# A change to a kernel

A Trainium2 kernel in Tile. Each change is traced through the code before it is run; then its result is given, and at the end why.

## The inputs

From the reference program:

~~~python
D_MODEL = 1024
BATCH = 1
SEQ = 2048
DEPTH = 2
N_EVEN = (DEPTH + 1) // 2
N_ODD = DEPTH // 2
NSA_HEADS = 8
NSA_KV_HEADS = 2
NSA_GROUP = NSA_HEADS // NSA_KV_HEADS
NSA_HEAD_DIM = 64
NSA_WIDTH = NSA_HEADS * NSA_HEAD_DIM
NSA_KV_WIDTH = NSA_KV_HEADS * NSA_HEAD_DIM
CMP_BLOCK = 32
CMP_STRIDE = 16
SLC_BLOCK = 64
SLC_TOPK = 8
WINDOW = 512
Q_BLOCK = 128
FORCE_BONUS = 1e4
NEG_INF = -1e30
SGU_GROUPS = 8
SGU_GROUP_DIM = 64
SGU_WIDTH = SGU_GROUPS * SGU_GROUP_DIM
SGU_CHUNK = 128
CONV_WIDTH = D_MODEL
CONV_KERNEL = 31
RMS_EPS = 1e-6
LN_EPS = 1e-5
EVEN_SPLIT_SIZES = (NSA_WIDTH, NSA_KV_WIDTH, NSA_KV_WIDTH, NSA_KV_WIDTH, NSA_KV_WIDTH,
                    NSA_KV_WIDTH, NSA_KV_WIDTH, 3 * NSA_HEADS, NSA_WIDTH,
                    SGU_WIDTH, SGU_WIDTH, SGU_WIDTH)
EVEN_IN_WIDTH = sum(EVEN_SPLIT_SIZES)
EVEN_MIX_WIDTH = NSA_WIDTH + SGU_WIDTH
kernel_name = "nsa_sgu_conformer_hybrid"
_first_inputs = setup_inputs
_narrow_inputs = setup_inputs
~~~

The reference program's inputs, by name, type and shape:

~~~text
x: float32 [1, 2048, 1024]
norm_pre: float32 [2, 1024]
norm_post: float32 [2, 1024]
even_w_in: float32 [1, 1024, 3352]
even_cmp_k_pe: float32 [1, 32, 64]
even_cmp_k_w1: float32 [1, 2048, 64]
even_cmp_k_w2: float32 [1, 64, 64]
even_cmp_v_pe: float32 [1, 32, 64]
even_cmp_v_w1: float32 [1, 2048, 64]
even_cmp_v_w2: float32 [1, 64, 64]
even_sgu_ln_g: float32 [1, 512]
even_sgu_ln_b: float32 [1, 512]
even_sgu_w: float32 [1, 8, 128, 128]
even_sgu_b: float32 [1, 8, 128]
even_w_out: float32 [1, 1024, 1024]
odd_w_in: float32 [1, 1024, 3072]
odd_dw_w: float32 [1, 31, 1024]
odd_dw_b: float32 [1, 1024]
odd_ln_g: float32 [1, 1024]
odd_ln_b: float32 [1, 1024]
odd_w_out: float32 [1, 1024, 1024]
~~~

## The kernel

This version passes the check below. Parts that the changes do not touch are left out, as marked.

~~~python
from contextlib import ExitStack
import concourse.bass as bass
import concourse.tile as tile
from concourse import mybir
from concourse.masks import make_identity
from concourse._compat import with_exitstack
F32 = mybir.dt.float32
F32R = mybir.dt.float32r
I32 = mybir.dt.int32
BF16 = mybir.dt.bfloat16
AF = mybir.ActivationFunctionType
ALU = mybir.AluOpType
AX = mybir.AxisListType
PSUM = bass.MemoryType.PSUM
DRAM = bass.MemoryType.DRAM
P = 128
S = 2048
D = 1024
KT = D // P
NT = S // P
HALF = 1024
NEG = -1e30
LOWEST = -3e38
PICKED = 1e30
TAPS = 31
RMS_EPS = 1e-6
LN_EPS = 1e-5
# ... lines 28 to 33 stand in the diff
        cuts[-2] = cuts[-1] - (cuts[-1] - cuts[-3]) // 2
    return list(zip(cuts, cuts[1:]))
class Halves:
    def __init__(self, parts):
        self.parts = parts
    def __getitem__(self, i):
        p, k, *rest = i
        return self.parts[k // 4][(p, k % 4, *rest)]
def merge(a, na, b, nb):
    ia = ib = 0
    while a is not None or b is not None:
        if b is None or (a is not None and ia * nb <= ib * na):
            if next(a, merge) is merge:
                a = None
            ia += 1
        else:
            if next(b, merge) is merge:
                b = None
            ib += 1
class Trunk:
    def __init__(self, ctx, tc, args):
        self.tc, self.nc, self.a, self.ctx = tc, tc.nc, args, ctx
        self.n = 0
        self.turns = 0
    def name(self, s):
        self.n += 1
        return f"{s}_{self.n}"
    def pool(self, ctx, name, bufs=1, space=None, side=None):
        kw = {} if space is None else {"space": space}
        if space is not DRAM:
            kw["reuse_waits"] = "tile"
        if side:
            kw["side"] = side
        return ctx.enter_context(self.tc.tile_pool(name=name, bufs=bufs, **kw))
    def tile(self, pool, shape, dt, tag, bufs=None):
        kw = {} if bufs is None else {"bufs": bufs}
        return pool.tile(shape, dt, name=self.name(tag), tag=tag, **kw)
    def split(self, hi, lo, src, hi_eng, lo_eng):
        if hi_eng is self.nc.scalar:
            self.nc.scalar.copy(hi, src)
        else:
            hi_eng.tensor_copy(hi, src)
        lo_eng.tensor_tensor(lo, src, hi.bitcast(F32), ALU.subtract)
    def rstd(self, pool, out, mean_sq, eps):
        v = self.nc.vector
        shape = list(out.shape)
        x = self.tile(pool, shape, F32, "rs_x", 2)
        i = self.tile(pool, shape, I32, "rs_i", 2)
        t = self.tile(pool, shape, F32, "rs_t", 2)
        v.tensor_scalar(x, mean_sq, eps, None, ALU.add)
        v.tensor_scalar(i, x.bitcast(I32), 1, None, ALU.logical_shift_right)
        v.tensor_scalar(out.bitcast(I32), i, -1, 0x5F3759DF, ALU.mult, ALU.add)
        v.tensor_scalar(x, x, -0.5, None, ALU.mult)
        for _ in range(3):
            v.tensor_tensor(t, out, out, ALU.mult)
            v.tensor_tensor(t, t, x, ALU.mult)
            v.scalar_tensor_tensor(out, t, 1.5, out, ALU.add, ALU.mult)
    def load_w(self, pool, pieces):
        nc = self.nc
        n = sum(p.shape[1] for p in pieces)
        raw = self.tile(pool, [P, KT, n], F32, "wraw", 1)
        o = 0
        for p in pieces:
            w = p.shape[1]
            nc.sync.dma_start(raw[:, :, o:o + w], p.rearrange("(k p) n -> p k n", p=P))
            o += w
        hi = self.tile(pool, [P, KT, n], F32R, "whi")
        lo = self.tile(pool, [P, KT, n], F32R, "wlo")
        self.split(hi, lo, raw, nc.scalar, nc.gpsimd)
        return hi, lo
    def dense_T(self, w, c0, hs):
        nc = self.nc
        whi, wlo = w
        outs = []
        for hhi, hlo in hs:
            o = self.tile(self.ps, [P, 512], F32, "A")
            for k in range(KT):
                wk = slice(c0, c0 + P)
                nc.tensor.matmul(o, whi[:, k, wk], hhi[:, k], start=(k == 0), stop=False)
                nc.tensor.matmul(o, whi[:, k, wk], hlo[:, k], start=False, stop=False)
                nc.tensor.matmul(o, wlo[:, k, wk], hhi[:, k], start=False, stop=(k == KT - 1))
            outs.append(o)
        return outs
    def dense_N(self, out, h, t0, w, c0, n):
        nc = self.nc
        whi, wlo = w
        hhi, hlo = h
        for k in range(KT):
            nc.tensor.matmul(out, hhi[:, k, t0:t0 + P], whi[:, k, c0:c0 + n],
                             start=(k == 0), stop=False)
            nc.tensor.matmul(out, hhi[:, k, t0:t0 + P], wlo[:, k, c0:c0 + n],
                             start=False, stop=False)
            nc.tensor.matmul(out, hlo[:, k, t0:t0 + P], whi[:, k, c0:c0 + n],
                             start=False, stop=(k == KT - 1))
    def load_rows(self, pool, rows, tags=None, tag="xin", bufs=4, pair_bufs=1):
# ... lines 129 to 135 stand in the diff
                x = pair[:, j % 2]
            self.nc.sync.dma_start(x, r)
            xs.append(x)
        return xs
    def normed_T(self, pool, xs, g, bufs, tags=("hhi", "hlo")):
        nc = self.nc
        n = 2 * KT // len(tags)
        parts = [self.tile(pool, [P, n, 512], F32R, t, bufs) for t in tags]
        hhi, hlo = parts if len(tags) == 2 else (Halves(parts[0:2]), Halves(parts[2:4]))
        ss = self.tile(pool, [P, 4], F32, "nss", 2)
        rs = self.tile(pool, [P, 4], F32, "nrs", 2)
        for j, x in enumerate(xs):
            junk = self.tile(pool, [P, D], BF16, "junk")
            nc.scalar.activation(junk, x, AF.Square, scale=1.0 / 32, accum_out=ss[:, j:j + 1])
        self.rstd(pool, rs, ss, RMS_EPS)
        for j, x in enumerate(xs):
            nc.vector.tensor_scalar(x, x, rs[:, j:j + 1], None, ALU.mult)
        for k in range(KT):
            pt = self.tile(self.ps, [P, 512], F32, "T", 2)
            for j in range(4):
                nc.tensor.transpose(pt[:, P * j:P * j + P], xs[j][:, P * k:P * k + P], self.ident)
            nc.scalar.activation(hhi[:, k], pt, AF.Copy, scale=g[:, k:k + 1])
            nc.vector.scalar_tensor_tensor(hlo[:, k], pt, g[:, k:k + 1], hhi[:, k].bitcast(F32),
                                           ALU.mult, ALU.subtract)
        return hhi, hlo
    def setup(self):
        nc, a = self.nc, self.a
        c = self.c = self.pool(self.ctx, "const")
        dr = self.dr = self.pool(self.ctx, "spill", 1, DRAM)
        self.q_d = dr.tile([2, 512, S], F32, name="q_d", tag="q_d")
        self.ksw_d = dr.tile([2, 256, S], F32, name="ksw_d", tag="ksw_d")
        self.vsw_d = dr.tile([S, 4, P], F32, name="vsw_d", tag="vsw_d")
        self.kvc_d = dr.tile([256, S], F32, name="kvc_d", tag="kvc_d")
# ... lines 169 to 182 stand in the diff
            self.nc.sync.dma_start(self.gpre[:, l], self.a["norm_pre"][l].rearrange("(k p) -> p k", p=P))
    def setup_sgu(self, pool):
        nc, a = self.nc, self.a
        wn = self.tile(pool, [P, D], F32, "xin", 4).rearrange("p (g j) -> p g j", g=8)
        nc.sync.dma_start(wn, a["even_sgu_w"][0].rearrange("g i j -> i g j"))
        nc.gpsimd.affine_select(out=wn, in_=wn, pattern=[[0, 8], [-1, P]], compare_op=ALU.is_ge,
                                fill=0.0, base=0, channel_multiplier=1)
        self.sw_hi = pool.tile([P, 8, P], F32R, name="sw_hi", tag="sw_hi")
        self.sw_lo = pool.tile([P, 8, P], F32R, name="sw_lo", tag="sw_lo")
        for q in range(2):
            pt = self.tile(self.ps, [P, 512], F32, "T", 2)
            for g in range(4):
                nc.tensor.transpose(pt[:, P * g:P * g + P], wn[:, 4 * q + g], self.ident)
            v = lambda t: t[:, 4 * q:4 * q + 4].rearrange("p g i -> p (g i)")
            self.split(v(self.sw_hi), v(self.sw_lo), pt, nc.scalar, nc.vector)
        self.sb = pool.tile([P, 8], F32, name="sb", tag="sb")
        nc.sync.dma_start(self.sb, a["even_sgu_b"][0].rearrange("g i -> i g"))
        self.sg = pool.tile([P, 2, 512], F32, name="sg", tag="sg")
        nc.sync.dma_start(self.sg[:, 0], a["even_sgu_ln_g"][0:1].partition_broadcast(P) if False
                          else a["even_sgu_ln_g"][0:1, :].to_broadcast([P, 512]))
        nc.sync.dma_start(self.sg[:, 1], a["even_sgu_ln_b"][0:1, :].to_broadcast([P, 512]))
    def project(self, half):
        nc, a = self.nc, self.a
        W = a["even_w_in"][0]
        t0 = half * HALF
        hp = self.hp
        col = lambda c0, n: W[:, c0:c0 + n]
        rows = lambda s: [a["x"][0, r:r + P, :] for r in range(s, s + 512, P)]
        x0 = self.load_rows(hp, rows(t0))
        wv = [self.load_w(self.wp, [col(C_V, 256)])]
        x1 = self.load_rows(hp, rows(t0 + 512), ("vhi", "vlo"))
        if half == 0:
            self.load_gpre()
        hs = [self.normed_T(hp, x, self.gpre[:, 0], 2) for x in (x0, x1)]
        if half == 0:
            self.setup_sgu(hp)
        def plain_T(w, c0, dst):
            for c, o in enumerate(self.dense_T(w, c0, hs)):
                st = self.tile(hp, [P, 512], F32, "stage", 4)
                nc.scalar.copy(st, o)
                nc.sync.dma_start(dst[:, t0 + 512 * c:t0 + 512 * c + 512], st)
        def split_T(w, c0, dst, f, scale):
            for c, o in enumerate(self.dense_T(w, c0, hs)):
                hi = self.tile(hp, [P, 512], F32R, "sthi", 2)
                lo = self.tile(hp, [P, 512], F32R, "stlo", 2)
                s = slice(t0 + 512 * c, t0 + 512 * c + 512)
                nc.scalar.mul(hi, o, scale)
                nc.vector.scalar_tensor_tensor(lo, o, scale, hi.bitcast(F32), ALU.mult, ALU.subtract)
                nc.sync.dma_start(dst[0, f:f + P, s], hi.bitcast(F32))
                nc.sync.dma_start(dst[1, f:f + P, s], lo.bitcast(F32))
        gvs = [self.tile(hp, [P, 4, 512], F32, "gv", 2) for _ in range(2)]
        wv.append(self.load_w(self.wp, [col(C_V + 256, 256)]))
        for i, w in enumerate(wv):
            for t in range(8):
                o = self.tile(self.ps, [P, 512], F32, "A")
                self.dense_N(o[:, :256], hs[t // 4], P * (t % 4), w, 0, 256)
                nc.scalar.activation(gvs[t // 4][:, t % 4, 256 * i:256 * i + 256], o[:, :256],
                                     AF.Gelu_apprx_tanh)
        w = self.load_w(self.wp, [col(C_KC, 256)])
# ... lines 242 to 244 left out
        for c in range(2):
# ... lines 246 to 248 left out
            rs = self.tile(hp, [P, 4], F32, "brs", 2)
            for t in range(4):
                st = self.tile(hp, [P, 6], F32, "bst", 2)
                nc.vector.bn_stats(st, gvs[c][:, t])
                nc.vector.bn_aggr(mv[:, t], st)
            self.rstd(hp, rs, mv[:, :, 1], LN_EPS)
            for t in range(4):
                v = gvs[c][:, t]
                nc.vector.tensor_scalar(v, v, mv[:, t, 0:1], rs[:, t:t + 1], ALU.subtract, ALU.mult)
                nc.vector.tensor_tensor(v, v, self.sg[:, 0], ALU.mult)
                nc.vector.tensor_tensor(v, v, self.sg[:, 1], ALU.add)
                self.split(vhi[:, t], vlo[:, t], v, nc.scalar, nc.vector)
            halves.append((vhi, vlo))
            if c == 0:
                w = self.load_w(self.wp, [col(C_KS, P), col(C_KW, P)])
                for ty in range(2):
                    split_T(w, P * ty, self.ksw_d, P * ty, 1.0)
            for g in range(8):
                o = self.tile(self.ps, [P, 512], F32, "A")
                for n, (wt, vt) in enumerate(((self.sw_hi, vhi), (self.sw_hi, vlo), (self.sw_lo, vhi))):
                    nc.tensor.matmul(o[:, :256], wt[:, g], vt[:, :, 64 * g:64 * g + 64],
                                     start=(n == 0), stop=(n == 2))
                nc.vector.tensor_scalar(gvs[c][:, :, 64 * g:64 * g + 64],
                                        o[:, :256].rearrange("p (n d) -> p n d", d=64),
                                        self.sb[:, g:g + 1], 0.5, ALU.add, ALU.mult)
        w = self.load_w(self.wp, [col(C_VS, P), col(C_VW, P + 24)])
        for t in range(8):
            o = self.tile(self.ps, [P, 512], F32, "A")
            self.dense_N(o[:, :280], hs[t // 4], P * (t % 4), w, 0, 280)
            kt = half * 8 + t
            st = self.tile(hp, [P, 4, P], F32R, "vstage", 2)
            self.split(st[:, :, 0:64], st[:, :, 64:128], o[:, :256].rearrange("p (y d) -> p y d", d=64),
                       nc.scalar, nc.vector)
            nc.sync.dma_start(self.vsw_d[P * kt:P * kt + P], st.bitcast(F32))
            nc.scalar.activation(self.gates[:, kt], o[:, 256:280], AF.Tanh, scale=0.5)
            nc.vector.tensor_scalar(self.gates[:, kt], self.gates[:, kt], 1.0, 0.25, ALU.add, ALU.mult)
        comp = self.compress(hp) if half == 1 else iter(())
# ... lines 286 to 292 left out
        for i in range(4):
# ... lines 294 to 297 left out
            for c, o in enumerate(self.dense_T(wu, P * (i % 2), hs)):
                st = self.tile(hp, [P, 512], F32, "stage", 4)
                nc.scalar.activation(st, o, AF.Gelu_apprx_tanh)
                gu.append(st)
            for c, o in enumerate(self.dense_T(wz, P * (i % 2), hs)):
                st = gu[c]
                th = self.tile(hp, [P, 512], F32, "th", 2)
# ... lines 305 to 317 left out
        for i in range(2):
            w = self.load_w(self.wp, [col(C_ZA + 256 * i, 256)])
            for j in range(2):
                f = 256 * i + P * j
                for c, o in enumerate(self.dense_T(w, P * j, hs)):
                    st = self.tile(hp, [P, 512], F32, "stage", 4)
                    th = self.tile(hp, [P, 512], F32, "th", 2)
# ... lines 325 to 328 left out
    def compress(self, pool):
# ... lines 330 to 334 left out
        for ty, nm in enumerate(("k", "v")):
            w2 = self.tile(pool, [P, P], F32, "w2")
# ... lines 337 to 343 left out
            src = self.tile(pool, [P, S], F32, "vhi")
            nc.sync.dma_start(src, self.kvc_d[P * ty:P * ty + P, :])
            w1d = a[f"even_cmp_{nm}_w1"][0].rearrange("(l d) e -> d l e", d=64)
            for l in range(0, 32, 8):
                raw, bhi, blo = part(F32), part(F32R), part(F32R)
# ... lines 349 to 371 left out
            h = self.tile(pool, [P, P], F32, "hs")
            th = self.tile(pool, [P, P], F32, "cth")
# ... lines 374 to 378 left out
            o1 = self.tile(self.ps, [P, 512], F32, "A")
            nc.tensor.transpose(o1[:, :P], h, self.ident)
            hs = self.tile(pool, [P, P], F32, "cth")
            nc.scalar.copy(hs, o1[:, :P])
            o2 = self.tile(self.ps, [P, 512], F32, "A")
# ... lines 384 to 396 left out
    def attention_consts(self, c):
# ... lines 398 to 400 left out
        nc.gpsimd.affine_select(out=self.winm[:, :P], in_=self.winm[:, :P], pattern=[[1, P]],
                                compare_op=ALU.is_gt, fill=NEG, base=0, channel_multiplier=-1)
        nc.gpsimd.affine_select(out=self.winm[:, 512:], in_=self.winm[:, 512:], pattern=[[-1, P]],
                                compare_op=ALU.is_ge, fill=NEG, base=0, channel_multiplier=1)
        self.cmpm = c.tile([P, 248], F32, name="cmpm", tag="cmpm")
        nc.gpsimd.memset(self.cmpm, 0.0)
        nc.gpsimd.affine_select(out=self.cmpm, in_=self.cmpm, pattern=[[-16, 248]],
                                compare_op=ALU.is_ge, fill=NEG, base=16 * 120 - 31,
                                channel_multiplier=1)
        self.rowok = c.tile([P, 1], F32, name="rowok", tag="rowok")
        nc.gpsimd.memset(self.rowok, 1.0)
        nc.gpsimd.affine_select(out=self.rowok, in_=self.rowok, pattern=[[0, 1]],
                                compare_op=ALU.is_ge, fill=0.0, base=-31, channel_multiplier=1)
        self.bonus = c.tile([P, NT, 32], F32, name="bonus", tag="bonus")
        nc.gpsimd.memset(self.bonus, 0.0)
        for u in range(2):
            r = slice(64 * u, 64 * u + 64)
            nc.gpsimd.affine_select(out=self.bonus[r], in_=self.bonus[r], pattern=[[2, NT], [-1, 32]],
                                    compare_op=ALU.is_ge, fill=NEG, base=u, channel_multiplier=0)
            flat = self.bonus[r].rearrange("p t j -> p (t j)")
# ... lines 421 to 423 left out
    def load_q(self, qt):
        nc, ap = self.nc, self.ap_
        hi = self.tile(ap, [P, 8, P], F32R, "qhi", 3)
        lo = self.tile(ap, [P, 4, P], F32R, "qlo", 3)
        src = self.q_d[:, :, P * qt:P * qt + P].rearrange("y (h d) t -> y d h t", d=64)
# ... lines 429 to 433 left out
    def load_kv(self, c):
        nc = self.nc
        s = slice(512 * c, 512 * c + 512)
        src = self.ksw_d[:, :, s].rearrange("x (y g d) t -> x g d y t", g=2, d=64)
# ... lines 438 to 443 left out
    def scores(self, out, q, g, r, K, ks):
        nc = self.nc
        hi, lo = q
        rows = slice(64 * g, 64 * g + 64)
# ... lines 448 to 452 left out
    def stage_c(self, qt, g, q):
# ... lines 454 to 457 left out
        o = self.tile(self.ps, [P, 4, P], F32, "A", 3)
# ... lines 459 to 471 left out
        if qt >= 4:
            pad = self.tile(ap, [P, 132], F32, "pad", 2)
            tmp = self.tile(ap, [P, P], F32, "ctmp", 2)
            imp = self.tile(ap, [P, 32], F32, "imp", 2)
            half = self.tile(ap, [P, 33], F32, "half", 2)
# ... lines 477 to 479 left out
            acc = pad[:, 1:129]
# ... lines 481 to 498 left out
    def stage_s(self, qt, g, pair, q, bm, out):
# ... lines 500 to 510 left out
        for r in range(2):
            h = 2 * pair + r
            n = end - w0
            for i, (s, e) in enumerate(pieces(w0, end)):
                o = self.tile(self.ps, [P, 512], F32, "A", 3)
                self.scores(o[:, :e - s], q, g, h, self.K[:, 1], slice(s, e))
                m0 = 640 - n + s - w0
# ... lines 518 to 522 left out
                o = self.tile(self.ps, [P, 512], F32, "A", 3)
# ... lines 524 to 550 left out
    def stage_v(self, qt, g, pair, Pc, Ps, Pw):
# ... lines 552 to 559 left out
        def turn(i):
# ... lines 561 to 567 left out
            hi = self.tile(ap, [P, 512], F32R, "pth", 5)
            lo = self.tile(ap, [P, 512], F32R, "ptl", 5)
            self.turns += 1
            if qt < 8 or self.turns % 5:
                self.split(hi[:, :n], lo[:, :n], pt[:, :n], nc.scalar, nc.vector)
            else:
                raw = self.tile(ap, [P, 512], F32, "ptr", 2)
                nc.scalar.copy(raw[:, :n], pt[:, :n])
                nc.scalar.copy(hi[:, :n], pt[:, :n])
                nc.gpsimd.tensor_tensor(lo[:, :n], raw[:, :n], hi[:, :n].bitcast(F32), ALU.subtract)
            return hi, lo
        LAG = 6
        ready = {}
        for i in range(0, len(items) + LAG, 2):
# ... lines 582 to 584 left out
            if i >= 0:
                hi, lo = ready.pop(i)
                for j, (_, v) in enumerate(items[i:i + 2]):
                    c = slice(256 * j, 256 * j + 256)
                    nc.tensor.matmul(O, v, hi[:, c], start=(i + j == 0), stop=False)
                    nc.tensor.matmul(O, v, lo[:, c], start=False, stop=(i + j == len(items) - 1))
            yield
# ... lines 592 to 595 left out
        nc.scalar.copy(t, O[64:128, :])
        nc.vector.tensor_tensor(t, O[0:64, :], t, ALU.add)
        store = lambda: nc.sync.dma_start(hd(self.ab_d[f:f + P, P * qt:P * qt + P]),
                                          t.rearrange("d (h t) -> d h t", t=P))
        if late:
            self.stores.append(store)
        else:
            store()
        yield
    def attention(self):
# ... lines 606 to 609 left out
        def front(i):
# ... lines 611 to 613 left out
            if p == 0:
                if g == 0:
                    while loaded[0] <= qt // 4:
# ... lines 617 to 623 left out
        for i, (qt, g, p) in enumerate(units):
            if p == 0:
                front(i + 4)
            if i == len(units) - EARLY:
                early = self.wout_early()
            if i >= len(units) - EARLY:
                next(early, None)
# ... lines 631 to 633 left out
            if prev is None:
                for _ in s:
                    pass
# ... lines 637 to 641 left out
        for _ in self.stage_v(*prev):
            pass
    def wout_pieces(self, W, raws, places, which, w, lo):
        nc = self.nc
        w = w if w else {}
        for i in which:
            n, h = divmod(i, 2)
            w[n, h] = [self.tile(pool, [P, 4, 512], F32R, tag) for pool, tag in places[i]]
            pool, tag, *bufs = raws[i]
            raw = self.tile(pool, [P, 4, 512], F32, tag, *bufs)
            nc.sync.dma_start(raw, W[512 * h:512 * h + 512, 512 * n:512 * n + 512]
                              .rearrange("(k p) n -> p k n", p=P))
            self.split(*w[n, h], raw, nc.scalar, lo)
        return w
    def wout_early(self):
        nc = self.nc
        self.w1 = {(0, h): [self.tile(self.w1p, [P, 4, 512], F32R, f"w{h}{p}") for p in "hl"] for h in range(2)}
        for k in range(KT):
            hi, lo = (t[:, k % 4] for t in self.w1[0, k // 4])
            raw = self.tile(self.ap_, [P, 512], F32, "ptr", 2)
            nc.sync.dma_start(raw, self.a["even_w_out"][0][P * k:P * k + P, 0:512])
            self.split(hi, lo, raw, nc.scalar, nc.gpsimd)
            yield
    def out_project(self, lhs, w, gpost, scale, resid, write):
        nc, pool = self.nc, self.lp
        hhi, hlo = lhs
        ys = []
        for n in range(2):
            y = self.tile(self.ps, [P, 512], F32, "A")
            for k in range(KT):
                wh, wl = (part[:, k % 4] for part in w[n, k // 4])
                nc.tensor.matmul(y, hhi[:, k], wh, start=(k == 0), stop=False)
                nc.tensor.matmul(y, hhi[:, k], wl, start=False, stop=False)
# ... lines 675 to 681 stand in the diff
        junk = self.tile(pool, [P, D], BF16, "junk")
        t = self.tile(pool, [P, D], F32, "yn")
        for n, y in enumerate(ys):
            nc.scalar.activation(junk[:, 512 * n:512 * n + 512], y, AF.Square, scale=scale / 32,
                                 accum_out=ss[:, n:n + 1])
        nc.vector.tensor_tensor(ss[:, 0:1], ss[:, 0:1], ss[:, 1:2], ALU.add)
        self.rstd(pool, rs, ss[:, 0:1], RMS_EPS)
        for n, y in enumerate(ys):
            c = slice(512 * n, 512 * n + 512)
            nc.vector.scalar_tensor_tensor(t[:, c], y, rs, gpost[:, c], ALU.mult, ALU.mult)
        nc.gpsimd.tensor_tensor(x, x, t, ALU.add)
        nc.sync.dma_start(write, x)
        yield x
    def load_gpost(self, l, scale):
        g = self.tile(self.lp, [P, D], F32, "gpost")
        self.nc.sync.dma_start(g, self.a["norm_post"][l:l + 1, :].to_broadcast([P, D]))
        if scale != 1.0:
            self.nc.vector.tensor_scalar(g, g, scale, None, ALU.mult)
# ... lines 700 to 702 left out
    def out1(self, inner):
        nc, a, lp = self.nc, self.a, self.lp
        order = [5, 7, 6, 4, 1, 3, 2, 0, *range(8, NT)]
        slots = ("wraw", "whiA", "wloA")
        raws = {}
        def load(n):
# ... lines 709 to 711 left out
            raw = raws[n] = self.tile(lp, [P, 12, P], F32, slots[(n + 2) % 3])
            nc.sync.dma_start(raw[:, 0:8], self.ab_d[:, s:s + P].rearrange("(k p) t -> p k t", p=P))
            nc.sync.dma_start(raw[:, 8:12], self.za_d[:, s:s + P].rearrange("(k p) t -> p k t", p=P))
        load(0)
        load(1)
        w = self.wout_pieces(a["even_w_out"][0], [(lp, f"h{i}") for i in range(4, 8)],
                             [[(inner, f"w{i}h"), (inner, f"w{i}l")] for i in range(4)], (2, 3), self.w1, nc.gpsimd)
        for store in self.stores:
            store()
        gpost = self.load_gpost(0, 1.0)
        hs, xs = {}, []
        for n, i in enumerate(order):
            s = P * i
            load(n + 2)
            raw = raws.pop(n)
            nc.vector.tensor_tensor(raw[:, 0:4], raw[:, 0:4], raw[:, 8:12], ALU.mult)
            lhs = [self.tile(lp, [P, KT, P], F32R, "b4", 5) for _ in range(2)]
            self.split(*lhs, raw[:, 0:8], nc.scalar, nc.vector)
            done = n in (4, 8)
            if done:
                first, norm, xs = min(i for i, _ in xs), [x for _, x in sorted(xs, key=lambda e: e[0])], []
            *_, x = self.out_project(lhs, w, gpost, 1.0, a["x"][0, s:s + P, :], self.x1_d[s:s + P, :])
            xs.append((i, x))
# ... lines 735 to 747 stand in the diff
            o = 0
            for p in pieces:
                w = p.shape[1]
                nc.sync.dma_start(raw[:, :, o:o + w], p.rearrange("(k p) n -> p k n", p=P))
                o += w
            where, tag = ((pool, "A"), (inner, "B"))[i % 2]
            hi = self.tile(where, [P, KT, 256], F32R, "whi" + tag)
            lo = self.tile(where, [P, KT, 256], F32R, "wlo" + tag)
            self.split(hi, lo, raw, nc.scalar, nc.gpsimd)
# ... lines 757 to 770 stand in the diff
                zw[k] = load([W[:, 2 * D + P * k:2 * D + P * k + 256]])
        def zgate(k):
# ... lines 773 to 868 stand in the diff
        for i, nm in enumerate(("odd_ln_g", "odd_ln_b")):
            nc.sync.dma_start(cv[:, i], a[nm][0].rearrange("(k p) -> p k", p=P))
        self.hcv = self.tile(pool, [P, 2, KT], F32, "hcv")
# ... lines 872 to 896 stand in the diff
        def mean(s):
            o = self.tile(self.ps, [P, 512], F32, "T", 2)
            nc.tensor.matmul(o[:, :256], self.mean1, s[:, 0], start=True, stop=True)
            return o[:, :256]
        for q in range(2):
            load(Y[q], self.yc_d, q)
        yield
        s = b4()
        v.tensor_tensor(s, Y[0], Y[1], ALU.add)
        fold(s)
        m = mean(s)
        yield
        sq = []
        for y in Y:
            v.tensor_tensor(y, y, wide(m), ALU.subtract)
            sq.append(b4())
            nc.scalar.activation(sq[-1], y, AF.Square)
        nc.gpsimd.tensor_tensor(sq[0], sq[0], sq[1], ALU.add)
        yield
# ... lines 916 to 922 stand in the diff
        yield
        if c < 2:
            zs = [b4(), b4()]
        else:
            z = self.tile(pool, [P, 8, 256], F32, f"h{6 + c % 2}")
            zs = [z[:, 0:4], z[:, 4:8]]
        for q in range(2):
            load(zs[q], self.z_d, q)
        ts = []
        for q, y in enumerate(Y):
            v.tensor_tensor(y, y, wide(rs), ALU.mult)
            for i in range(4):
                k = 4 * q + i
                nc.scalar.activation(y[:, i], y[:, i], AF.Identity, scale=self.hcv[:, 0, k:k + 1],
                                     bias=self.hcv[:, 1, k:k + 1])
            ts.append(b4())
            nc.scalar.activation(ts[q], y, AF.Tanh)
        yield
        for y, t, z in zip(Y, ts, zs):
            v.scalar_tensor_tensor(y, t, 1.0, y, ALU.add, ALU.mult)
            nc.gpsimd.tensor_tensor(y, y, z, ALU.mult)
        yield
        hi, lo = (self.tile(pool, [P, KT, 256], F32R, f"h{2 * (c % 2) + i}") for i in range(2))
        for q, y in enumerate(Y):
            s = slice(4 * q, 4 * q + 4)
            self.split(hi[:, s], lo[:, s], y, nc.scalar, nc.gpsimd)
# ... lines 949 to 1012 stand in the diff
        c = self.pool(mid, "mid")
        self.Kc = c.tile([P, 2, P], F32R, name="Kc", tag="Kc")
        self.Vc = c.tile([P, 2, P], F32R, name="Vc", tag="Vc")
        self.gates = c.tile([P, NT, 24], F32, name="gates", tag="gates")
        with ExitStack() as ctx:
            self.ps = self.pool(ctx, "ps1", 4, PSUM)
            self.hp = self.pool(ctx, "hp")
            self.wp = self.pool(ctx, "wp", 2)
            for half in range(2):
                self.project(half)
        w1 = self.ctx.enter_context(ExitStack())
        self.w1p = self.pool(w1, "w1", side="right")
        with ExitStack() as ctx:
            kv = self.pool(ctx, "kv")
            self.V = {c: kv.tile([P, 4, 4, P], F32R, name=f"V{c}", tag=f"V{c}") for c in (3, 2, 1, 0)}
            self.K = kv.tile([P, 2, 2, S], F32R, name="K", tag="K")
            with ExitStack() as c1:
                self.ps = self.pool(c1, "psa", 4, PSUM)
                self.ap_ = self.pool(c1, "attn")
                self.attention_consts(self.ap_)
                self.attention()
        mid.close()
        self.tail(w1)
_INS = ["x", "norm_pre", "norm_post", "even_w_in", "even_cmp_k_pe", "even_cmp_k_w1", "even_cmp_k_w2",
        "even_cmp_v_pe", "even_cmp_v_w1", "even_cmp_v_w2", "even_sgu_ln_g", "even_sgu_ln_b",
        "even_sgu_w", "even_sgu_b", "even_w_out", "odd_w_in", "odd_dw_w", "odd_dw_b", "odd_ln_g",
        "odd_ln_b", "odd_w_out"]
@with_exitstack
def trunk_kernel(ctx: ExitStack, tc: tile.TileContext, args):
    Trunk(ctx, tc, args).run()
def kernel(**inputs):
    import numpy as np
# ... lines 1045 to 1048 left out
    for name in _INS:
        v = np.ascontiguousarray(inputs[name])
        arrays[f"in_{name}_dram"] = v
        args[name] = nc.dram_tensor(f"in_{name}_dram", v.shape, mybir.dt.from_np(v.dtype),
                                    kind="ExternalInput").ap()
    args["out"] = nc.dram_tensor("out_0_dram", (1, S, D), F32, kind="ExternalOutput").ap()
# ... lines 1055 to 1058 left out
~~~

## The check

Each version is built for the chip and then run in the instruction-level simulator with its race detector on. The run must end, and the outputs must be finite and agree with the reference within bounds. A version can fail by a data race, a semaphore race, a deadlock, NaN or inf, wrong values, a read of memory that it has not written, or a refusal by the build. The simulator fills memory that was never written with NaN and refuses most reads of bytes that still belong to an earlier tile. Tile gives a tile its slot at its first write; tiles of one tag take their slots in the order in which the code first writes them, while other ready work may be reordered; a deadlock over slots is found when the kernel is built. The race detector takes semaphore waits and drains, with what follows from them, as order. Queue order serves between TensorE's matmuls and transposes, except in the row-tile case below; on another engine it does not order a compute instruction's write after an earlier compute instruction's read, whatever the distance. It also counts as data races, when nothing orders them, two engines on one PSUM bank and 32-partition quadrant, reads included; two matmuls from different row tiles of one tiling mode into one bank and quadrant; and two Pool instructions in which different Q7 cores both read or both write the same 16 partitions, the cores being counted from each operand's start partition. A wait on an engine's compute instruction covers its earlier compute instructions. Most reads of SBUF or PSUM bytes last written under another tensor's name are refused, padding included.

## Change 1, to the kernel above

~~~diff
--- before.py
+++ after.py
@@ -28,6 +28,8 @@
 C_Q, C_KC, C_VC, C_KS, C_VS, C_KW, C_VW, C_G, C_ZA, C_U, C_V, C_ZB = (
     0, 512, 640, 768, 896, 1024, 1152, 1280, 1304, 1816, 2328, 2840)
 EARLY = 12
+PACE = 3.6, 1.8
+ON_POOL = (1, 4, 6), (1, 4)
 def pieces(a, b):
     cuts = [*range(a, b, 512), b]
     if len(cuts) > 2 and cuts[-1] - cuts[-2] < 256:
@@ -129,7 +131,7 @@
         xs = []
         for j, r in enumerate(rows):
             if tags is None:
-                x = self.tile(pool, [P, D], F32, tag, bufs)
+                x = self.tile(pool, [P, D + 32] if tag == "y" else [P, D], F32, tag, bufs)[:, :D]
             else:
                 if j % 2 == 0:
                     pair = self.tile(pool, [P, 2, D], F32, tags[j // 2], pair_bufs)
@@ -169,14 +171,12 @@
         self.za_d = dr.tile([512, S], F32, name="za_d", tag="za_d")
         self.ab_d = dr.tile([D, S], F32, name="ab_d", tag="ab_d")
         self.x1_d = dr.tile([S, D], F32, name="x1_d", tag="x1_d")
-        self.y_d = dr.tile([D, 8, 256], F32, name="y_d", tag="y_d")
-        self.yc_d = dr.tile([D, 8, 256], F32, name="yc_d", tag="yc_d")
-        self.z_d = dr.tile([D, 8, 256], F32, name="z_d", tag="z_d")
-        self.dwr_d = dr.tile([D, 47], F32, name="dwr_d", tag="dwr_d")
-        self.same = c.tile([P, 16], F32, name="same", tag="same")
+        self.yc_d = dr.tile([D, S], F32, name="yc_d", tag="yc_d")
+        self.z_d = dr.tile([D, S], F32, name="z_d", tag="z_d")
+        self.taps = c.tile([P, KT, TAPS], F32, name="taps", tag="taps")
+        self.cb = c.tile([P, KT], F32, name="cb", tag="cb")
         self.ident = c.tile([P, P], F32, name="ident", tag="ident")
         make_identity(nc, self.ident)
-        nc.vector.tensor_reduce(self.same, self.ident.rearrange("q (j c) -> q c j", c=16), AX.X, ALU.add)
         self.gpre = c.tile([P, 2, KT], F32, name="gpre", tag="gpre")
     def load_gpre(self):
         for l in range(2):
@@ -675,7 +675,7 @@
                 nc.tensor.matmul(y, hlo[:, k], wh, start=False, stop=(k == KT - 1))
             ys.append(y)
             yield
-        x = self.tile(pool, [P, D], F32, "x", 5)
+        x = self.tile(pool, [P, D], F32, "x", 6)
         nc.sync.dma_start(x, resid)
         ss = self.tile(pool, [P, 2], F32, "oss", 2)
         rs = self.tile(pool, [P, 1], F32, "ors", 2)
@@ -735,13 +735,10 @@
             if done:
                 hs[first // 4] = self.normed_T(lp, norm, self.gpre[:, 1], 1, self.chunk_tags(first // 4))
         return [hs[0], hs[1]]
-    def layer1_in(self, inner, half, hs, conv=None):
+    def layer1_in(self, inner, half, hs, early):
         nc, a, pool = self.nc, self.a, self.lp
         W = a["odd_w_in"][0]
-        m0 = half * P
-        by_phase = lambda t, c: t[:, :, 64 * c:64 * c + 64].rearrange("q p m -> q m p")
-        flat = lambda t: t.rearrange("q (m p) -> q m p", p=8)
-        self.piece = getattr(self, "piece", 0)
+        t0 = half * HALF
         def load(pieces):
             i, self.piece = self.piece, self.piece + 1
             raw = self.tile(pool, [P, KT, 256], F32, "wraw")
@@ -757,14 +754,28 @@
             return hi, lo
         def gated(k):
             w = load([W[:, i * D + P * k:i * D + P * k + P] for i in range(2)])
-            yt = self.tile(pool, [P, 8, P], F32, "b4", 5)
+            if half and k >= 6:
+                y = self.tile(self.late_conv, [P, HALF + 32], F32, "y", 2)
+            else:
+                y = self.tile(early, [P, HALF + 32], F32, "y", 5)
+            if half:
+                nc.scalar.copy(y[:, 0:32], self.hist[:, k])
+            else:
+                nc.gpsimd.memset(y[:, 0:32], 0.0)
             th = self.tile(pool, [P, 2, 512], F32, "b4", 5)
-            for c, o in enumerate(self.dense_T(w, P, hs)):
+            for c in range(2):
+                o, = self.dense_T(w, P, hs[c:c + 1])
                 nc.scalar.activation(th[:, c], o, AF.Tanh, scale=0.5)
-            for c, o in enumerate(self.dense_T(w, 0, hs)):
-                nc.vector.scalar_tensor_tensor(by_phase(yt, c), flat(th[:, c]), 1.0, flat(o),
+                self.beat()
+            for c in range(2):
+                o, = self.dense_T(w, 0, hs[c:c + 1])
+                nc.vector.scalar_tensor_tensor(y[:, 32 + 512 * c:544 + 512 * c], th[:, c], 1.0, o,
                                                ALU.add, ALU.mult)
-            nc.sync.dma_start(self.y_d[P * k:P * k + P, :, m0:m0 + P], yt)
+                self.beat()
+            if not half:
+                nc.scalar.copy(self.hist[:, k], y[:, HALF:])
+            e = "p" if k in ON_POOL[half] else "v"
+            self.work[e].append(self.conv(k, half, y, early, e))
         zw = {}
         def zload(k):
             if k < KT and k not in zw:
@@ -773,96 +784,78 @@
             zload(k)
             zload(k + 2)
             w = zw.pop(k)
-            st = [self.tile(pool, [P, 8, P], F32, "b4", 5) for _ in range(2)]
+            st = [self.tile(pool, [P, 2, 512], F32, "b4", 5) for _ in range(2)]
             for c in range(2):
                 th = self.tile(pool, [P, 2, 512], F32, "b4", 5)
                 for j in range(2):
                     o, = self.dense_T(w, P * j, hs[c:c + 1])
                     nc.scalar.activation(th[:, j], o, AF.Tanh, scale=0.5)
-                    nc.vector.scalar_tensor_tensor(by_phase(st[j], c), flat(th[:, j]), 1.0, flat(o),
-                                                   ALU.add, ALU.mult)
+                    nc.vector.scalar_tensor_tensor(st[j][:, c], th[:, j], 1.0, o, ALU.add, ALU.mult)
+                    self.beat()
                     yield
             for j in range(2):
-                nc.sync.dma_start(self.z_d[P * (k + j):P * (k + j) + P, :, m0:m0 + P], st[j])
+                nc.sync.dma_start(self.z_d[P * (k + j):P * (k + j) + P, t0:t0 + HALF],
+                                  st[j].rearrange("p c t -> p (c t)"))
         for k in range(KT):
             gated(k)
-            if conv and k:
-                conv(k - 1)
+        yield
         for k in range(0, KT, 2):
             yield from zgate(k)
     def load_hs(self, conv):
         rows = lambda s: [self.x1_d[r:r + P, :] for r in range(s, s + 512, P)]
-        xs = (self.load_rows(self.lp, rows(HALF), tag="x", bufs=5),
-              self.load_rows(conv, rows(HALF + 512), ("yraw", "yraw"), pair_bufs=2))
+        xs = (self.load_rows(self.lp, rows(HALF), tag="x", bufs=6),
+              [x[:, :D] for x in self.load_rows(conv, rows(HALF + 512), tag="y", bufs=5)])
         return [self.normed_T(self.lp, x, self.gpre[:, 1], 1, self.chunk_tags(c)) for c, x in enumerate(xs)]
     def conv_setup(self, c):
         nc, a = self.nc, self.a
-        nq = 47
+        nc.sync.dma_start(self.cb, a["odd_dw_b"][0].rearrange("(k p) -> p k", p=P))
         dwn = self.tile(c, [P, D], F32, "xin", 4)[:TAPS]
         nc.sync.dma_start(dwn, a["odd_dw_w"][0])
-        rev = self.tile(c, [TAPS, nq], F32, "rev")
-        nc.gpsimd.memset(rev, 0.0)
-        nc.gpsimd.affine_select(out=rev, in_=rev, pattern=[[1, nq]], compare_op=ALU.not_equal,
-                                fill=1.0, base=-37, channel_multiplier=1)
-        dwr = self.tile(c, [P, KT, nq], F32, "dwr")
+        o = self.tile(self.ps, [P, 512], F32, "A")
         for k in range(KT):
-            o = self.tile(self.ps, [P, 512], F32, "A")
-            nc.tensor.matmul(o[:, :nq], dwn[:, P * k:P * k + P], rev, start=True, stop=True)
-            nc.scalar.mul(dwr[:, k], o[:, :nq], 0.5)
-        nc.sync.dma_start(self.dwr_d.rearrange("(k p) q -> p k q", p=P), dwr)
-    def conv_bias(self, pool, tmp):
+            nc.tensor.matmul(o[:, 32 * k:32 * k + TAPS], dwn[:, P * k:P * k + P], self.ident[:TAPS, :TAPS],
+                             start=True, stop=True)
+        for k in range(KT):
+            nc.scalar.mul(self.taps[:, k], o[:, 32 * k:32 * k + TAPS], 0.5)
+    def conv(self, k, half, y, pool, eng):
         nc = self.nc
-        b = self.tile(tmp, [P, KT], F32, "cb_in")
-        nc.sync.dma_start(b, self.a["odd_dw_b"][0].rearrange("(k p) -> p k", p=P))
-        out = self.tile(pool, [P, 8, KT], F32, "cb")
-        o = self.tile(self.ps, [P, 512], F32, "A")
-        for g in range(8):
-            sel = self.tile(tmp, [P, 8, 16], F32, "cb_sel", 2)
-            nc.vector.tensor_copy(sel, self.ident[:, None, 16 * g:16 * g + 16].to_broadcast([P, 8, 16]))
-            nc.tensor.matmul(o[:, 8 * g:8 * g + 8], sel.rearrange("q p c -> q (p c)"), b, start=True, stop=True)
-        nc.scalar.copy(out.rearrange("q g k -> q (g k)"), o[:, :64])
-        self.cb = out
-    def conv(self, pool, k):
-        nc = self.nc
-        nq = 47
-        wt = self.tile(pool, [P, 8, 40], F32, "wt")
-        for p in range(8):
-            nc.sync.dma_start(wt[16 * p:16 * p + 16], self.dwr_d[P * k:P * k + P, 7 - p:nq - p]
-                              .rearrange("(g c) q -> c g q", c=16))
-        wh = self.tile(pool, [P, 8, 40], F32R, "wh", 2)
-        wl = self.tile(pool, [P, 8, 40], F32R, "wl", 2)
-        self.split(wh, wl, wt, nc.vector, nc.vector)
-        cols = lambda t, g: t[:, g].bitcast(F32)[:, :, None].to_broadcast([P, 40, 16])
-        chan = self.same[:, None, :].to_broadcast([P, 40, 16])
-        shape = lambda t: t.rearrange("q j (x c) -> q (j x) c", c=16)
-        by_row = lambda d, p: d[P * k:P * k + P, p, :].rearrange("(g c) m -> c g m", c=16)
-        raw = self.tile(pool, [P, 8, 260], F32, "yraw", 2)
-        nc.gpsimd.memset(raw[:, :, 0:4], 0.0)
-        for p in range(8):
-            nc.sync.dma_start(raw[16 * p:16 * p + 16, :, 4:], by_row(self.y_d, p))
-        hi = self.tile(pool, [P, 8, 260], F32R, "yhi")
-        lo = self.tile(pool, [P, 8, 260], F32R, "ylo")
-        for g2 in range(0, 8, 2):
-            s2 = slice(g2, g2 + 2)
-            self.split(hi[:, s2], lo[:, s2], raw[:, s2], nc.scalar, nc.vector)
-            o = self.tile(self.ps, [P, 2, 256], F32, "A")
-            for i in range(2):
-                g = g2 + i
-                ch = self.tile(pool, [P, 5, P], F32R, "ch", 2)
-                cl = self.tile(pool, [P, 5, P], F32R, "cl", 2)
-                nc.vector.tensor_tensor(shape(ch), cols(wh, g), chan, ALU.mult)
-                nc.vector.tensor_tensor(shape(cl), cols(wl, g), chan, ALU.mult)
-                n = 0
-                for j in range(5):
-                    s = slice(4 - j, 260 - j)
-                    for w, y in ((ch, hi), (ch, lo), (cl, hi)):
-                        nc.tensor.matmul(o[:, i], w[:, j], y[:, g, s], start=(n == 0), stop=(n == 14))
-                        n += 1
-            for i in range(2):
-                g = g2 + i
-                nc.scalar.activation(raw[:, g, 4:], o[:, i], AF.Identity, bias=self.cb[:, g, k:k + 1])
-        for p in range(8):
-            nc.sync.dma_start(by_row(self.yc_d, p), raw[16 * p:16 * p + 16, :, 4:])
+        win = lambda j: y[:, 2 + j:2 + j + HALF]
+        w = lambda j: self.taps[:, k, j:j + 1]
+        b = self.cb[:, k:k + 1]
+        if eng == "v":
+            acc = self.tile(self.ps, [P, HALF], F32, "acc", 1)
+            nc.vector.tensor_scalar(acc, win(0), w(0), b, ALU.mult, ALU.add)
+            yield
+            for j in range(1, TAPS):
+                out = acc
+                if j == TAPS - 1:
+                    out = self.tile(self.late_conv, [P, HALF], F32, "cout", 1)
+                nc.vector.scalar_tensor_tensor(out, win(j), w(j), acc, ALU.mult, ALU.add)
+                if j < TAPS - 1:
+                    yield
+        else:
+            out = self.tile(pool, [P, HALF], F32, "cacc", 1)
+            nc.scalar.activation(out, win(0), AF.Identity, scale=w(0), bias=b)
+            for j in range(1, TAPS):
+                t = self.tile(pool, [P, HALF], F32, "prod", 2)
+                nc.scalar.activation(t, win(j), AF.Copy, scale=w(j))
+                nc.gpsimd.tensor_tensor(out, out, t, ALU.add)
+                if j < TAPS - 1:
+                    yield
+        nc.sync.dma_start(self.yc_d[P * k:P * k + P, HALF * half:HALF * half + HALF], out)
+        yield
+    def pump(self, nv, np):
+        for e, n in (("v", nv), ("p", np)):
+            q = self.work[e]
+            while n > 0 and q:
+                if next(q[0], self) is self:
+                    q.pop(0)
+                else:
+                    n -= 1
+    def beat(self):
+        self.beats += 1
+        nv, np = (int(r * self.beats) - int(r * (self.beats - 1)) for r in PACE)
+        self.pump(nv, np)
     def layer1_consts(self):
         nc, a, pool = self.nc, self.a, self.lp
         cv = self.tile(pool, [P, 2, KT], F32, "cv")
@@ -872,25 +865,19 @@
         nc.vector.tensor_scalar(self.hcv, cv, 0.5, None, ALU.mult)
         self.mean1 = self.tile(pool, [P, P], F32, "mean1")
         nc.gpsimd.memset(self.mean1, 1.0 / D)
-    def chunk2(self, d, c, q):
-        h, p = c // 4, 2 * (c % 4)
-        return d[512 * q:512 * q + 512, p:p + 2, P * h:P * h + P].rearrange("(k c) p m -> c k p m", c=P)
     def gated_norm(self, c, slots, hand):
         nc, pool = self.nc, self.lp
         v = nc.vector
         b4 = lambda: self.tile(pool, [P, 4, 256], F32, "b4", 5)
         wide = lambda t: t[:, None, :].to_broadcast([P, 4, 256])
-        if c < 2:
-            Y = [self.tile(pool, [P, 4, 256], F32, "x", 5) for _ in range(2)]
+        if c < 3:
+            Y = [self.tile(pool, [P, 4, 256], F32, "x", 6) for _ in range(2)]
         else:
             y = self.tile(slots[0], [P, 8, 256], F32, slots[1])
             Y = [y[:, 0:4], y[:, 4:8]]
-        h, p = c // 4, 2 * (c % 4)
         def load(dst, src, q):
-            for i in range(4):
-                r = P * (4 * q + i)
-                nc.sync.dma_start(dst[:, i].rearrange("c (p m) -> c p m", p=2),
-                                  src[r:r + P, p:p + 2, P * h:P * h + P])
+            nc.sync.dma_start(dst, src[512 * q:512 * q + 512, 256 * c:256 * c + 256]
+                              .rearrange("(i c) t -> c i t", c=P))
         def fold(s):
             v.tensor_tensor(s[:, 0:2], s[:, 0:2], s[:, 2:4], ALU.add)
             v.tensor_tensor(s[:, 0], s[:, 0], s[:, 1], ALU.add)
@@ -916,7 +903,7 @@
         fold(sq[0])
         var = mean(sq[0])
         yield
-        rs = self.tile(self.w2, [P, 256], F32, "lrs", 2)
+        rs = self.tile(self.w2, [P, 256], F32, "lrs", 1)
         v.tensor_scalar(rs, var, LN_EPS, None, ALU.add)
         v.reciprocal(rs, rs)
         nc.scalar.sqrt(rs, rs)
@@ -949,64 +936,68 @@
         hand[c] = hi, lo
         yield
     def out2(self, c, i, lhs, w, gpost):
-        rows = lambda d: d.rearrange("(m p) d -> p m d", p=8)
-        h, p = c // 4, 2 * (c % 4) + i
-        tok = lambda d: rows(d)[p, P * h:P * h + P, :]
+        s = 256 * c + P * i
+        tok = lambda d: d[s:s + P, :]
         ts = slice(P * i, P * i + P)
         return self.out_project([t[:, :, ts] for t in lhs], w, gpost, 0.5, tok(self.x1_d), tok(self.a["out"][0]))
     def tail(self, w1):
         with ExitStack() as ctx:
-            self.ps = self.pool(ctx, "ps2", 6, PSUM)
+            self.ps = self.pool(ctx, "ps2", 4, PSUM)
             lp = self.lp = self.pool(ctx, "late")
             with ExitStack() as c1:
                 hs = self.out1(self.pool(c1, "o1", side="right"))
             w1.close()
             inner = self.pool(ctx, "l1", side="right")
             self.layer1_consts()
-            with ExitStack() as c2:
-                self.conv_bias(lp, self.pool(c2, "cbs", side="right"))
-            for _ in self.layer1_in(inner, 0, hs):
-                pass
+            self.work, self.beats, self.piece = {"v": [], "p": []}, 0, 0
+            cl = self.late_conv = self.pool(ctx, "conv_l", side="right")
+            self.hist = cl.tile([P, KT, 32], F32, name="hist", tag="hist")
             c2 = ctx.enter_context(ExitStack())
             cp = self.pool(c2, "conv", side="right")
-            z = self.layer1_in(inner, 1, self.load_hs(cp), lambda k: self.conv(cp, k))
+            for _ in self.layer1_in(inner, 0, hs, cp):
+                pass
+            z = self.layer1_in(inner, 1, self.load_hs(cp), cp)
             step = lambda g, n=1: [next(g, None) for _ in range(n)]
-            step(z, 2)
-            self.conv(cp, KT - 1)
+            step(z, 3)
+            while self.work["p"]:
+                self.pump(1, 1)
             c2.close()
             wp = self.w2 = self.pool(ctx, "w2", side="right")
             n = 8
             hand = {}
-            own = [None] * 2 + [(lp, "wraw"), (inner, "whiB"), (inner, "wloB"), (lp, "h4"), (lp, "h5"), (lp, "wraw")]
+            own = [None] * 3 + [(lp, "h4"), (lp, "h5"), (lp, "wraw"), (lp, "h4"), (lp, "h5")]
             ln = [self.gated_norm(c, own[c], hand) for c in range(n)]
-            places = [[(wp, f"w{i}h"), (wp, f"w{i}l")] for i in range(3)] + [[(lp, "whiA"), (lp, "wloA")]]
+            places = [[(wp, f"w{i}h"), (wp, f"w{i}l")] for i in range(2)] + [[(inner, "whiB"), (inner, "wloB")], [(lp, "whiA"), (lp, "wloA")]]
             zs = lambda: step(z)
             l = lambda c: c < n and step(ln[c])
             step(z, 4)
             l(0), zs(), l(0), zs(), l(0), l(1), l(1), zs()
             wout = lambda which, w=None: self.wout_pieces(self.a["odd_w_out"][0], [(lp, "wraw")] * 4, places, which, w, self.nc.vector)
-            w = wout(range(3))
+            w = wout(range(2))
             l(0), l(1), zs(), l(0), l(1), zs(), l(0), l(1), zs(), l(0), l(1), zs()
-            wout([3], w)
+            wout([2], w)
             gpost = self.load_gpost(1, 0.5)
             l(2), zs(), l(1), zs(), l(2), zs(), zs()
+            wout([3], w)
             l(0), l(2), l(2), l(3), l(3), l(4)
             for c in range(n):
                 t = [self.out2(c, i, hand[c], w, gpost) for i in range(2)]
-                step(t[0])
+                beat = lambda: self.pump(3, 0)
+                step(t[0]), beat()
                 l(c + 2)
                 l(c + 1)
                 l(c + 3)
+                step(t[1]), beat()
+                l(c + 2)
+                if c:
+                    l(c + 4)
+                step(t[0]), beat()
                 step(t[0])
-                l(c + 2)
-                step(t[0])
-                step(t[1])
                 l(c + 3)
                 l(c + 2)
-                step(t[1])
+                step(t[1]), beat()
                 l(c + 4)
                 step(t[1])
-                l(c + 5)
     def run(self):
         self.setup()
         mid = self.ctx.enter_context(ExitStack())
~~~

### Trace

1. The diff, hunk by hunk.
- Constants: `PACE`, `ON_POOL`.
- `load_rows`: tag `"y"` tiles become `[P, D + 32]`, sliced to `:D`.
- `setup`: `y_d`, `dwr_d`, `same` go; `yc_d`, `z_d` become `[D, S]`; new `taps`, `cb`.
- `out_project`: tag `"x"` 5 to 6 slots.
- `gated`: `y` `[P, 1056]` in SBUF (`early` 5 slots, `late_conv` 2), `hist`, generators queued in `self.work`.
- `zgate`: plain token order, `beat()`.
- `load_hs`: second chunk in tag `"y"`.
- `conv_setup`: `cb` by DMA, eight matmuls into one `"A"` tile.
- `conv`: VectorE path on PSUM `"acc"`; ScalarE plus GpSimd path on `"cacc"`, `"prod"`; `pump`, `beat`.
- `gated_norm`, `out2`: token-contiguous chunks of 256, `"lrs"` 1 slot.
- `tail`: `ps2` 6 to 4, pools `conv_l`, `conv`, new step order, `pump(3, 0)`.

2. Window indices. `y` column 32 + t holds token t. Output t needs token t - 30 + j, column t + 2 + j, which is `win(j)`. For j = 30 the slice is 32:1056, inside the tile. `hist[:, k]` takes `y[:, HALF:]`, the last 32 tokens, in half 0 and is read in half 1. The index map holds.

3. `conv_setup`. Each matmul writes columns 32k to 32k + 30 with `start=True, stop=True`; nothing accumulates, so cleared bits do no harm. The reads cover the same 31 columns. The call site is in lines left out. PSUM in `tail`: `"A"` 4 banks, `"T"` 2, `"acc"` 4 KiB = 2, total 8. It fits.

4. Operand legality. The VectorE tap has `win(j)` in SBUF and `acc` as the only PSUM input, fp32. The Trainium skill, "PSUM — Partial Sum Buffer", allows VectorE one PSUM tensor input and 4-byte writes. The Pool add uses SBUF only, all operands from partition 0, so each core keeps its own 16 partitions.

5. Step counts. A "v" generator yields 1 + 29 + 1 = 31 times; a "p" generator 29 + 1 = 30 times. After b beats at most int(3.6 b) and int(1.8 b) steps are issued. Each half has 32 beats in `gated` and 16 in `zgate`. A generator is appended only after the 4 beats of its own k.

6. Half 0, "v" queue (k = 0, 2, 3, 5, 7; 155 steps). Beats 1 to 4 find it empty, 14 steps lost. k = 0 runs from beat 5 and ends in beat 13 (int(46.8) - 14 = 32); k = 2 was appended after beat 12, so no gap. At beat 48: 172 - 14 = 158 ≥ 155, drained. "p" queue (1, 4, 6): k = 1 starts at beat 9 (base 14), ends in beat 25; at beat 48, 86 - 14 = 72 of 90 steps, so k = 6 has 18 steps left.

7. Question: do five `"y"` slots suffice in half 0? y5 is first written after beat 20; y0 ended at beat 13. y6 after beat 24: "v" has 72 steps, y2 ended at 62. y7 after beat 28: y1 ended at beat 25. Every request has a freed slot earlier in program order.

8. `load_hs`. Four rows go into `"y"`; only y6 is live, so 4 of 5 slots are free. The leftover steps of k = 6 come later but the rows do not need that slot. Only `:D` is written and only `:D` is read.

9. Half 1, beats 49 to 80 in `gated`. "v" gets k = 0, 2, 3, 5, 6, 7 (186 steps), "p" gets 1, 4. "v" restarts at beat 53, base int(187.2) = 187. y0 to y3 take the four row slots; y4 (after beat 64) has old y6 (done by beat 58) or y0 (beat 61); y5 likewise. y6, y7 have two own slots. No slot cycle. At beat 80 "v" has 288 - 187 = 101 steps: k = 0, 2, 3 done, k = 5 at 8.

10. `step(z, 3)`: the first `next` runs all `gated` up to the bare `yield`, two more give beats 81, 82: "v" 295 - 187 = 108. "p" total needed: 150; issued int(147.6) - 14 = 133 (k = 1 was queued after beat 56, before old k = 6 ended). The loop runs 17 pumps plus one that pops: 18 "v" steps, total 126 ≥ 124. So k = 5, the last "v" reader of a `cp` tile, is fully issued before `c2.close()`. k = 6 has 2 steps done, and uses no `cp` tile.

11. After the close. 14 `zgate` yields remain, beats 83 to 96: int(345.6) - 295 = 50 steps, total 176 of 186. `step(z, 4)` plus 1 + 1 + 1 + 4 + 2 = 13, then the first of `zs(), zs()` is the 14th; the next issues the last `z_d` stores. k = 6 ends at 155 (beat 91); k = 7 has 10 steps left, finished by the four `pump(3, 0)` of c = 0 (12 ≥ 10), the store at the fourth.

12. Question: is `yc_d` for half 1 read before k = 7 is stored? Chunks 4 to 7 are half 1. `l(4)` at the end of `l(0), l(2), l(2), l(3), l(3), l(4)` is the first step of chunk 4. The first `yield` of `gated_norm` comes after `load(Y[q], self.yc_d, q)` for both q; `fold` and `mean` are definitions, with no yield. So this step issues the load of rows 512:1024, columns 1024:1280. Rows 896:1024 there belong to k = 7, half 1, whose store comes only at the fourth beat of c = 0.

13. Testing the count for slack. To finish k = 7 before that `l(4)`, 186 steps are needed and 176 are issued; no `pump` lies between the last `zs()` and the loop. The shortfall of 10 equals what the loop's pumps supply, so it is no rounding matter. The `if c:` guard delays only the steps of chunk 4 that follow its load, not the load. Only the definitions of `fold` and `mean` stand between that of `load` and its calls, so no hidden yield precedes the load.

14. Consequence. Dependencies follow program order, so the load has no earlier writer for those bytes, and the later store waits behind the read. The order is fixed, so there is no race; the bytes read were never written and hold NaN. They flow through `s`, `mean`, the variance and the output rows 1024 to 1279. The DMA read itself comes before any arithmetic on them.

15. Remaining places. Chunks 0 to 2 read `z_d` half 0, complete. Three chunks hold six `"x"` tiles, but chunks 0 and 1 are finished or finishing when `out_project` requests its own. `wout([2])` overwrites `whiB` after zgate loads alternate A/B; `wout([3])` follows the last `zs()`. `h4`, `h5` are reused after the last `zgate` matmul. The SBUF total cannot be formed from the printed pools; a refusal for space stays possible.

16. Weighing. No deadlock was found in the slot traces, and a space refusal is only possible. The read of unwritten `yc_d` rows 896:1024 by chunk 4 is certain on every schedule. It should be reported as a read of unwritten memory; if the simulator lets the DRAM read through, it would surface as NaN instead. The forecast is failure at that read.

Verdict before the run: it reads memory that it has not written, or goes out of bounds (chance of passing: 6 in 100).

### Result

The version was refused by the build.

~~~text
ValueError: Not enough space for pool "o1" with 32 kb per partition, max_allocated=0 in MemoryType.SB. There was 28.21875 kb per partition left
  Pool allocated at kernel.py:69
  line 1047, in kernel: trunk_kernel(tc, args)
~~~

## Trying a fix

The build finds 28.21875 KiB left for "o1", which needs four 8 KiB tiles, 32 KiB: 3872 bytes short. The sixth "x" slot in "late" costs 4096 bytes, while "taps" and "cb" add 1024 and the removed "same" and old "cb" give back 320; so the "x" slot sets it off. A repair must return at least 3872 bytes and still house chunk 2. At its first step conv k = 6 has ended, so a "late_conv" slot of "y" can hold its second half; five "x" slots hold the rest. Two further places are mended. Step 12 found that chunk 4 reads `yc_d` before k = 7 is stored, so the queue is drained first. Also, `wout([2], w)` takes "whiB" while z piece 23, an odd one, still has matmuls to come; piece 22's "whiA" is free there, so the two calls change places.

~~~diff
--- before.py
+++ after.py
@@ -676,5 +676,5 @@
             ys.append(y)
             yield
-        x = self.tile(pool, [P, D], F32, "x", 6)
+        x = self.tile(pool, [P, D], F32, "x", 5)
         nc.sync.dma_start(x, resid)
         ss = self.tile(pool, [P, 2], F32, "oss", 2)
@@ -804,5 +804,5 @@
     def load_hs(self, conv):
         rows = lambda s: [self.x1_d[r:r + P, :] for r in range(s, s + 512, P)]
-        xs = (self.load_rows(self.lp, rows(HALF), tag="x", bufs=6),
+        xs = (self.load_rows(self.lp, rows(HALF), tag="x", bufs=5),
               [x[:, :D] for x in self.load_rows(conv, rows(HALF + 512), tag="y", bufs=5)])
         return [self.normed_T(self.lp, x, self.gpre[:, 1], 1, self.chunk_tags(c)) for c, x in enumerate(xs)]
@@ -872,5 +872,7 @@
         wide = lambda t: t[:, None, :].to_broadcast([P, 4, 256])
         if c < 3:
-            Y = [self.tile(pool, [P, 4, 256], F32, "x", 6) for _ in range(2)]
+            second = (self.late_conv, "y", 2) if c == 2 else (pool, "x", 5)
+            Y = [self.tile(where, [P, 4, 256], F32, tag, bufs)
+                 for where, tag, bufs in ((pool, "x", 5), second)]
         else:
             y = self.tile(slots[0], [P, 8, 256], F32, slots[1])
@@ -976,8 +978,10 @@
             w = wout(range(2))
             l(0), l(1), zs(), l(0), l(1), zs(), l(0), l(1), zs(), l(0), l(1), zs()
-            wout([2], w)
+            wout([3], w)
             gpost = self.load_gpost(1, 0.5)
             l(2), zs(), l(1), zs(), l(2), zs(), zs()
-            wout([3], w)
+            wout([2], w)
+            while self.work["v"]:
+                self.pump(1, 0)
             l(0), l(2), l(2), l(3), l(3), l(4)
             for c in range(n):
~~~

"o1" gets 32.21875 KiB for its 32 KiB, 224 bytes to spare. The later right-side pools total 63744 bytes at most, below the at least 65536 that "w1" and "o1" take together. Chunk 2 asks for its "y" slot at beat 93, with 165 VectorE steps issued and k = 6 ended at 155. The drain stores k = 7 before chunk 4 loads. The remaining risk is a slot cycle in "b4" or around the left-out tags of `chunk_tags`, smaller than the chance of passing. Chance of passing: 76 in 100.

The patched version passed the check.

The run confirms that every pool now fits and that the outputs agree with the reference; the patched version was not run on a chip. The space fault is cured, with the change kept. The drain puts the last ten steps of k = 7 before `out2` in program order, where the change had spread them among its steps. Neither the drain nor the exchange of `wout([2], w)` and `wout([3], w)` was tested alone, so neither is proven necessary.

## Why change 1 failed

A pool must fit whole beside the pools still open; the rule comes from the build's message. Before the change, the same "o1" fitted with 28896 + 4800 − 32768 = 928 bytes to spare, and that margin was all that protected it.

For DRAM tiles the rule is that a load sees only stores issued before it in program order. Chunk 4 broke it by the counts of steps 12 and 13; no run reached that fault.

On a chip. The build refuses this version, so no program exists and nothing reaches a chip.

The trace in hindsight. Step 15 went wrong: "The SBUF total cannot be formed from the printed pools". It assumed this without listing what is open beside "o1", and step 1 had noted `"x"` 5 to 6 without any step pricing it.

Most of the tags are printed. "late" comes to about 143.1 KiB: `wraw`, `whiA`, `wloA` 24, `h0` to `h7` 64, `b4` 20, `x` 24, `gpost` 4, `yn` 4, `junk` 2, small tiles about 1.1. With "const" 1.6, "w1" 32 and "o1" 32 the sum is about 208.7 KiB. The Trainium skill, "SBUF — State Buffer", gives about 208 KiB usable per partition. The build's shortfall is larger than this sum shows; about 3 KiB is not accounted for by printed lines.

Step 15 also passed over z piece 23, whose matmuls still read `whiB` when `wout([2], w)` is traced. Step 16 then ranked a run-time read above a build refusal. In step 11, k = 6 ends at beat 90 (126 + 324 − 295 = 155), not 91. The counts of steps 12 and 13 hold, and the patched version drains the queue for them.

To carry over. When a change adds slots or tiles to a long-lived SBUF pool, add up the pools open at each later pool opening, including phases the change does not otherwise touch, and settle that sum before ranking any run-time fault.
